# A change to a kernel

A Trainium2 kernel in raw Bass. Each change is traced through the code before it is run; then its result is given, and at the end why.

## The inputs

From the reference program:

~~~python
D_MODEL = 1024
BATCH = 1
SEQ = 512
DEPTH = 1
CONV_W = D_MODEL // 2
N_HEADS = 8
HEAD_DIM = (D_MODEL - CONV_W) // N_HEADS
ATTN_W = N_HEADS * HEAD_DIM
IN_COLS = 3 * CONV_W + 3 * ATTN_W
CONV_K = 3
D_FF = 2816
PLE_DIM = 256
DILATED_PAIRS = ((128, 1), (512, 4), (2048, 16))
BLOCK = 128
EPS = 1e-6
MIX_WIDTH = D_MODEL
A_HEADS = 4
A_DV = MIX_WIDTH // 2 // A_HEADS
A_DK = A_DV // 2
B_HEADS = 4
B_DV = MIX_WIDTH // 2 // B_HEADS
B_DK = B_DV // 2
A_QK = A_HEADS * A_DK
A_V = A_HEADS * A_DV
B_QK = B_HEADS * B_DK
B_V = B_HEADS * B_DV
GLA_RANK = 16
GLA_GATE_TEMP = 16.0
CONV_W_2 = 3
CHUNK = 64
IN_WIDTHS = (2 * A_QK, A_V, A_V, 4 * A_HEADS, B_QK, B_QK, B_V, B_V, 2 * GLA_RANK)
IN_COLS_2 = 2 * A_QK + A_V + A_V + 4 * A_HEADS + B_QK + B_QK + B_V + B_V + 2 * GLA_RANK
_drawn_inputs = setup_inputs
def setup_inputs(seed=0):
    out = dict(first_inputs(seed))
    for name, value in second_inputs(seed + 1).items():
        if name != "x":
            out[name + "_2"] = value
    return out
def setup_inputs(seed=0):
    import zlib
    import numpy as np
    out = dict(_drawn_inputs(seed))
    spreads = {}
    factors = {'conv_b': 7.12,
     'ffn_conv_b': 8.0,
     'g_ple': 6.096,
     'mlstm_conv_b_2': 4.954,
     'mlstm_norm_2': 3.201,
     'gla_b_2': 34.865,
     'ffn_conv_b_2': 6.084,
     'gla_norm_2': 5.644}
    for name, (base, spread) in spreads.items():
        noise = np.random.default_rng([zlib.crc32(name.encode()), seed]).standard_normal(out[name].shape)
        drawn = base * np.exp(spread * noise) if base else spread * noise
        out[name] = __import__('jax').numpy.asarray(drawn.astype(out[name].dtype))
    for name, factor in factors.items():
        out[name] = (out[name] * factor).astype(out[name].dtype)
    return out
~~~

## The kernel

This version passes the check below. Parts that the changes do not touch are left out, as marked.

~~~python
from contextlib import ExitStack
import concourse.bass as bass
from concourse import mybir
F32 = mybir.dt.float32
F32R = mybir.dt.float32r
ALU = mybir.AluOpType
ACT = mybir.ActivationFunctionType
P = 128
T = 512
NT = T // P
D = 1024
DK = D // P
DFF = 2816
FC = DFF // P
CW = 512
CK = CW // P
H1 = 8
HD = 64
H2 = 4
DV = 128
UW = 8 * P
NS = 6
EPS = 1e-6
# ... lines 24 to 27 left out
def _param_columns():
    at = 0
# ... lines 30 to 38 left out
class Stage:
    def __init__(self, sem, base):
        self.sem = sem
        self.base = base
UNITS = {}
def _unit_table():
    at = 0
# ... lines 46 to 52 stand in the diff
NU = _unit_table()
FRONT = ("q0", "k0", "v0", "v1", "v2", "v3", "q1", "k1", "c0", "c1", "c2", "c3", "q2", "c4", "k2", "c5", "c6",
         "c7", "c8", "c9", "c10", "c11", "q3", "k3")
PLACE = {name: i for i, name in enumerate(FRONT)}
DENSE = tuple(name for name in FRONT if name[0] != "v")
# ... lines 58 to 61 left out
DOWN_TILES = (6, 6, 5, 5)
FB = 3
WB = 4
def tokens(j, n=1):
    return slice(j * P, (j + n) * P)
def build(nc, dram, out):
    ctx = ExitStack()
    with ctx:
        base = [(nc.sbuf_base + 63) // 64 * 64]
        def put(name, shape, dt, at=None):
            size = 4
            for s in shape[1:]:
                size *= s
            if at is None:
                at = base[0]
                base[0] += (size + 31) // 32 * 32
            return nc.alloc_sbuf_tensor_at(name, shape, dt, offset=at)
        KB = 1024
        X = put("X", [P, DK, T], F32)
        S_at = base[0]
        SH = put("SH", [P, FC, T], F32R)
        SL = put("SL", [P, FC, T], F32R)
        A_at = base[0]
        AH = put("AH", [P, DK, T], F32R)
        AL = put("AL", [P, DK, T], F32R)
        WL_at = base[0]
        RAW = put("RAW", [P, NS, UW], F32)
        WL = put("WL", [P, NS, UW], F32R, WL_at)
        WH = put("WH", [P, NS, UW], F32R)
# ... lines 91 to 94 left out
        SQ = put("SQ", [P, 2, T], F32)
# ... lines 96 to 98 left out
        COL = put("COL", [P, 256], F32)
# ... lines 100 to 104 left out
        SEL_at = base[0]
# ... lines 106 to 129 left out
        PAIRS = NT * H1 // 2
        EARLY = 4
        RC, RCH = COL[:, 252:256], COL[:, 224:228]
        MX, NM, DEN, RD = (COL[:, 32 * i:32 * i + 32] for i in range(1, 5))
        YS = COL[:, 160:164]
        PIN = put("PIN", [P, 2, T], F32, TMP_at)
        PH = put("PH", [P, 2, T], F32R, TMP_at + 4 * KB)
        PL = put("PL", [P, 2, T], F32R, TMP_at)
# ... lines 138 to 142 left out
        YB = put("YB", [P, H2, T], F32, R + 8 * KB)
        AO = put("AO", [P, NT, CW], F32, R + 16 * KB)
        KQT = put("KQT", [P, 2, 2, T], F32, R + 24 * KB)
        XG = put("XG", [P, 2, T], F32, R + 32 * KB)
# ... lines 147 to 150 left out
        AK = put("AK", [P, 2, T], F32, R + 52 * KB)
        LVS = put("LVS", [P, 7, 2, T], F32, A_at)
        AQ = put("AQ", [P, 2, T], F32, A_at + 28 * KB)
        BR = put("BR", [P, H2, T], F32, A_at)
        NUM = put("NUM", [P, 2 * NT, DV + 1], F32, A_at + 17 * KB)
        YM = put("YM", [P, H2, T], F32, R + 24 * KB)
        TANH = (put("TANH0", [P, T], F32, R + 48 * KB), put("TANH1", [P, T], F32, R + 50 * KB))
        KQH = (put("KQH0", [P, 2, T], F32R, R + 24 * KB), put("KQH1", [P, 2, T], F32R, A_at + 8 * KB))
        AKL = put("AKL", [P, 2, T], F32R, R + 52 * KB)
        AQL = put("AQL", [P, 2, T], F32R, A_at + 28 * KB)
# ... lines 161 to 167 stand in the diff
        def sem(name):
            return ctx.enter_context(nc.semaphore(name))
        def prm(name, i=0, rows=slice(0, P)):
            return PRM[rows, PCOLS[name] + i:PCOLS[name] + i + 1]
        def at(t, i, j=0, per=1):
            return t[:, per * i + j, :]
        def prm_at(name, off, i, per, j):
            c = PCOLS[name] + off + j + per * i
            return PRM[:, c:c + 1]
        def ge(eng, s, v, more=0):
            if isinstance(s, Stage):
                s, more = s.sem, more + s.base
            eng.wait_ge(s, v + more)
        def wait(eng, s, i, per, v):
            if per * i + v > 0:
                ge(eng, s, per * i + v)
        CG = COL[:, 0:128].rearrange("p (t g r) -> p t g r", t=NT, g=4)
        BSS, MSS, DN, NRM = COL[:, 128:144], COL[:, 144:160], COL[:, 164:172], COL[:, 172:204]
        LOGS = (TMP[:, 0:2, :], AQ[:])
        MINS = (TMP[:, 2:4, :], AK[:])
# ... lines 188 to 199 left out
        EPS_C, EPS64_C, ONE_C = prm("eps", 0), prm("eps", 1), prm("eps", 2)
        s_raw = [sem(f"s_raw{i}") for i in range(NS)]
        s_hi = sem("s_hi")
        s_split = sem("s_split")
        s_used = sem("s_used")
        s_xin = [sem(f"s_xin{i}") for i in range(4)]
        s_prm = sem("s_prm")
        s_cst = sem("s_cst")
        s_bt = sem("s_bt")
# ... lines 209 to 225 stand in the diff
        s_v, s_rc, s_rcd = sem("s_v"), sem("s_rc"), sem("s_rcd")
        s_cuf, s_cx, s_c0, s_yc, s_ycsq, s_ycacc, s_ycms, s_ycsd, s_yn, s_yl = (
            sem(f"s_{w}") for w in ("cuf", "cx", "c0", "yc", "ycsq", "ycacc", "ycms", "ycsd", "yn", "yl"))
        s_s, s_sc, s_nm, s_e, s_pt, s_ptc, s_pv, s_ya, s_yss, s_yan, s_yt, s_yh = (
            sem(f"s_{w}") for w in ("s", "sc", "nm", "e", "pt", "ptc", "pv", "ya", "yss", "yan", "yt", "yh"))
        s_ynh = sem("s_ynh")
        FS = {"ffn": {}, "ffn2": {}}
        for w in ("pad", "t1", "ta", "t3", "act", "up", "h", "sh", "sl"):
            s_chunk = sem(f"s_ffn_{w}")
            FS["ffn"][w], FS["ffn2"][w] = Stage(s_chunk, 0), Stage(s_chunk, FC)
        s_pin, s_ph, s_pl, s_pgt, s_sg, s_pm, s_ppj, s_pp = (
# ... lines 237 to 244 left out
        s_firsthi, s_first, s_rsp, s_hsp, s_hbt, s_ycsp, s_ycb = (
            sem(f"s_{w}") for w in ("firsthi", "first", "rsp", "hsp", "hbt", "ycsp", "ycb"))
# ... lines 247 to 257 left out
            return NUM[:, m, :]
        HSUM, HROOT = (2, 7, 7, 7), (3, 2, 7, 7, 7, 7, 7, 7)
        HTILE = tuple(RQ[:, e % 4, :] for e in range(6)) + (SQ[:, 0, :], SQ[:, 1, :])
# ... lines 261 to 271 stand in the diff
        s_vb, s_aof, s_dd, s_ee, s_lv, s_gs, s_gb, s_sad, s_sao, s_go, s_oc, s_ybq = (
            sem(f"s_{w}") for w in ("vb", "aof", "dd", "ee", "lv", "gs", "gb", "sad", "sao", "go", "oc", "ybq"))
        s_apad, s_a1, s_a3, s_aqk, s_br, s_va, s_zero = (
            sem(f"s_{w}") for w in ("apad", "a1", "a3", "aqk", "br", "va", "zero"))
        s_bc, s_ms2, s_ad, s_w, s_sw, s_mo, s_hb, s_hf, s_hst, s_gn, s_y2t, s_y2h, s_y2l = (
            sem(f"s_{w}") for w in ("bc", "ms2", "ad", "w", "sw", "mo", "hb", "hf", "hst", "gn", "y2t",
# ... lines 278 to 287 stand in the diff
            def load_x(k):
                sp.dma_start(X[:, k:k + 2, :], dram["x"][:, k:k + 2, :]).then_inc(s_xin[k // 2], 16)
            sp.dma_start(RAW[:, 0, :], dram["w"][0]).then_inc(s_raw[0], 16)
            load_x(0)
            sp.dma_start(PRM[:], dram["params"]).then_inc(s_prm, 16)
            load_x(2)
            sp.dma_start(RAW[:, 1, :], dram["w"][1]).then_inc(s_raw[1], 16)
            load_x(4)
            load_x(6)
            sp.dma_start(CST[:], dram["consts"]).then_inc(s_cst, 16)
            for u in range(2, NU):
                slot, width = u % NS, width_of(u)
                if u >= NS:
                    sp.wait_ge(s_used, u - NS + 1)
# ... lines 302 to 311 stand in the diff
                slot, width = u % NS, width_of(u)
                if u >= NS:
                    pool.wait_ge(s_used, u - NS + 1)
                pool.wait_ge(s_raw[slot], 16 * (u // NS + 1))
                nc.gpsimd.tensor_scalar(WH[:, slot, 0:width], RAW[:, slot, 0:width], 1.0, 1.0, ALU.mult, ALU.mult
                                        ).then_inc(s_hi, 1)
                pool.wait_ge(s_hi, u + 1)
                nc.gpsimd.tensor_tensor(WL[:, slot, 0:width], RAW[:, slot, 0:width],
                                        WH[:, slot, 0:width].bitcast(F32), ALU.subtract).then_inc(s_split, 1)
# ... lines 321 to 324 left out
            for half in range(2):
                c = slice(half * UW // 2, (half + 1) * UW // 2)
                nc.gpsimd.tensor_scalar(WH[:, 0, c], RAW[:, 0, c], 1.0, 1.0, ALU.mult, ALU.mult
                                        ).then_inc(s_hi if half else s_firsthi, 1)
                pool.wait_ge(s_hi if half else s_firsthi, 1)
                nc.gpsimd.tensor_tensor(WL[:, 0, c], RAW[:, 0, c], WH[:, 0, c].bitcast(F32), ALU.subtract
                                        ).then_inc(s_split if half else s_first, 1)
# ... lines 332 to 336 left out
            pool.wait_ge(s_ql, H1)
# ... lines 338 to 345 left out
            for m in range(H2):
                pool.wait_ge(s_y2h, m + 1)
                nc.gpsimd.tensor_tensor(YL[:, H2 + m, :], BR[:, m, :], YH[:, H2 + m, :].bitcast(F32),
                                        ALU.subtract).then_inc(s_y2p, 1)
# ... lines 350 to 358 stand in the diff
                nc.tensor.matmul(o, lh, rh, start=start, stop=False)
                nc.tensor.matmul(o, lh, rl, start=False, stop=False)
                return nc.tensor.matmul(o, ll, rh, start=False, stop=stop)
            def ready(u):
                pe.wait_ge(s_split, u + 1)
            def col_tiles(u, slots, tiles, o, hi, lo, each=None, start=True, stop=True):
                s = u % NS
# ... lines 366 to 415 left out
            def root_columns(n):
                ge(pe, s_acc[n], DK - 1)
                for part, src in enumerate((ACC, SQ[:, 1, :])):
                    if part:
                        ge(pe, s_sq[n], DK)
                    for t in range(NT):
                        ins = nc.tensor.matmul(pb[6][:, t:t + 1], src[:, tokens(t)], INVD[:, 0:1],
                                               start=(part == 0 and t == 0), stop=(part == 1 and t == NT - 1),
                                               skip_group_check=True)
                ins.then_inc(s_ms[n].sem, 1)
            def root_broadcast(n):
                for t in range(NT):
                    if t < 2:
                        ge(pe, s_diag[n], t + 1)
                    else:
                        ge(pe, s_adiag[n], t - 1)
                    ins = nc.tensor.matmul(RSP[:, tokens(t)], INVD, DIAG[:, t, :], start=True, stop=True)
                ins.then_inc(s_bcast[n].sem, 1)
# ... lines 434 to 478 left out
                    ins = col_tiles(u, tiles, tiles, pb[u], AH, AL, s_gl["mix"], tiles[0] == 0, tiles[-1] == DK - 1)
# ... lines 480 to 496 left out
                    column_sums(pb[2], ACC, INVD[:, 0:1], 1).then_inc(s_ms["mix"].sem, 1)
# ... lines 498 to 542 left out
            def out_early(n):
                m, half = divmod(n, 2)
# ... lines 545 to 594 left out
            pe.wait_ge(s_sc, 2 * PAIRS)
# ... lines 596 to 614 left out
            for m in range(4, DK):
                u = uo + 4 + m // 2
                if m % 2 == 0:
# ... lines 618 to 624 stand in the diff
                        u = u0 + 2 * c + w
                        ready(u)
                        wait(pe, s, 0, 1, c - FB + 1)
                        col_unit(u, pb[2 * (c % FB) + w], AH, AL, each).then_inc(s_used, 1)
                        if root is not None and w == 0:
                            statistic(root)
                if f == "ffn2":
                    pe.wait_ge(s_mix, DK)
                    side_by_side(u0, range(4), AH, AL, (s_gh[norm], s_gl[norm]), {DK - 1: lambda: statistic(norm)})
                else:
                    ge(pe, s_x["ffn"], 4)
                    chunk(0, s_gl[norm])
# ... lines 637 to 646 stand in the diff
                        if q == 3 and m == 0:
                            ge(pe, S["sl"], FC)
                        ins = col_tiles(u, range(nt), range(k0, k0 + nt), pb[4 + m % 2], SH, SL,
                                        start=(q == 0), stop=(q == 3))
                        ins.then_inc(s_used, 1)
                        k0 += nt
# ... lines 653 to 659 stand in the diff
                ready(u)
                if m >= 4:
                    pe.wait_ge(s_pp, m - 3)
                ins = col_tiles(u, range(2 * (m % 4), 2 * (m % 4) + 2), range(2), pb[PBANK[m % 4]], PH, PL)
# ... lines 664 to 669 left out
            for m in range(DK):
# ... lines 671 to 676 left out
                col_unit(u, pb[m % 2], AH, AL, s_gl["ple"] if m == 0 else None).then_inc(s_used, 1)
# ... lines 678 to 837 left out
            def lstm_mix(n):
# ... lines 839 to 842 left out
                for d in range(2):
# ... lines 844 to 847 left out
                    for i in tiles:
# ... lines 849 to 851 left out
                        first = j == (0 if d == 0 else i) and m % 3 == 0
# ... lines 853 to 867 left out
            def turn_output(n):
# ... lines 869 to 879 left out
                src = YB[:, n, :] if n < H2 else YM[:, n - H2, :]
# ... lines 881 to 897 left out
            pe.wait_ge(s_bcc, 2 * H2)
            pe.wait_ge(s_yg, H2)
            u0 = UNITS["wo2"][0]
# ... lines 901 to 903 left out
            for q, k in enumerate(order):
# ... lines 905 to 910 left out
                for n in range(WB):
                    s = (u0 + n) % NS
                    ins = mm3(pb[n], WH[:, s, tokens(k)], WL[:, s, tokens(k)], YH[:, k, :], YL[:, k, :],
# ... lines 914 to 916 left out
            for m in range(WB, DK):
                ready(u0 + m)
                pe.wait_ge(s_mix, m - WB + 1)
# ... lines 920 to 928 stand in the diff
            def link(ins):
                n_ac[0] += 1
                ins.then_inc(s_ac, 1)
                act.wait_ge(s_ac, n_ac[0])
            A = nc.scalar.activation
            def norm_tile(n, gain, i, per, j, hi, x=None, split=True):
                src = at(X, i, j, per) if x is None else x
                if split:
                    wait(act, s_x[n], i, per, j + 1)
                    A(at(hi, i, j, per), src, ACT.Copy, scale=prm_at(gain, 0, i, per, j)).then_inc(s_gh[n].sem, 1)
                wait(act, s_acc[n], i, per, j - 1)
                A(SQ[:, j % 2, :], src, ACT.Square).then_inc(s_sq[n].sem, 1)
            def root_of_columns(n):
                ge(act, s_ms[n], 1)
                A(RCOL, pb[6][:, 0:NT], ACT.Sqrt, bias=prm("eps", 3), scale=2.0 ** -20).then_inc(s_sd[n].sem, 1)
                ge(act, s_rs[n], 1)
                for t in range(2, NT):
                    A(DIAG[:, t, :], IDENT, ACT.Copy, scale=RCOL[:, t:t + 1]).then_inc(s_adiag[n].sem, 1)
            def norm_root(n, bank=6):
                ge(act, s_ms[n], 1)
                A(RS[:], pb[bank], ACT.Sqrt, bias=EPS_C).then_inc(s_sd[n].sem, 1)
# ... lines 950 to 959 left out
                A(SQ[:, k % 2, :], X[:, k, :], ACT.Square).then_inc(s_sq["mix"].sem, 1)
# ... lines 961 to 963 left out
            A(RS[:], pb[3], ACT.Copy).then_inc(s_sd["mix"].sem, 1)
# ... lines 965 to 971 left out
            def column_roots(ht):
                if ht:
                    act.wait_ge(s_hsp, 2 * ht)
                for e in (2 * ht, 2 * ht + 1):
                    act.wait_ge(s_hms, 2 * ht + 2)
                    q, c = e % 2 == 0, slice(8 * (e % 2), 8 * (e % 2) + 8)
                    A(HCOL[:, c], pb[HSUM[ht]][:, c], ACT.Sqrt, bias=EPS64_C if q else EPS_C,
                      scale=1.0 if q else 1.0 / HD).then_inc(s_hsd, 1)
# ... lines 980 to 1085 left out
            for b in range(CK):
                A(YH[:, CK + b, :], pb[4 + b], ACT.Copy, scale=prm("g_oa", b)).then_inc(s_yh, 1)
            def x_tiles(n, gain, hi):
                for m in range(DK):
                    norm_tile(n, gain, m // 2, 2, m % 2, hi)
            for m in range(DK):
                ge(act, s_x["ffn"], m + 1)
                A(AH[:, m, :], X[:, m, :], ACT.Copy, scale=prm("g_ffn", m)).then_inc(s_gh["ffn"].sem, 1)
            for m in range(DK):
# ... lines 1095 to 1101 stand in the diff
                    wait(act, S["pad"], i, 2, j + 1)
                    wait(act, S["h"], i, 2, j - 1)
                    A(TMP[:, j, :], PAD[:, j, 0:T], ACT.Identity, bias=prm_at("fcb" + sfx, 0, i, 2, j),
                      scale=prm_at("fcw" + sfx, 0, i, 2, j)).then_inc(S["t1"].sem, 1)
                    wait(act, S["t3"], i, 2, j + 1)
                    A(TMP[:, j, :], TMP[:, j, :], func).then_inc(S["act"].sem, 1)
                    wait(act, S["h"], i, 2, j + 1)
                    A(at(SH, i, j, 2), TMP[:, 2 + j, :], ACT.Copy).then_inc(S["sh"].sem, 1)
# ... lines 1110 to 1135 stand in the diff
                else:
                    act.wait_ge(s_ppj, m - m // 4 + 1)
                A(PP[:, m, :], pb[PBANK[m % 4]], ACT.Copy).then_inc(s_pp, 1)
                if m == 3:
                    norm_root("ple")
                    act.dma_start(SEL[64:96, 0:H2 * P], dram["gla_w"]).then_inc(s_sel, 16)
            for m in range(DK + 2):
# ... lines 1143 to 1147 left out
                if m >= 2:
                    act.wait_ge(s_pm, 2 * (m - 1))
                    A(X[:, m - 2, :], pb[SBANK[(m - 2) % 4]], ACT.Copy).then_inc(s_x["mix2"].sem, 1)
                    norm_tile("mix2", "pre2", (m - 2) // 2, 2, m % 2, GH)
            norm_root("mix2", 2)
            A(RC, pb[3][:, 0:NT], ACT.Sqrt, bias=EPS_C).then_inc(s_rcd, 1)
            act.dma_start(LM[:], dram["masks"]).then_inc(s_lm, 16)
            for d in range(2):
                act.dma_start(SEL[64 * d:64 * d + 40, d * H2 * P:(d + 1) * H2 * P],
                              dram["selectors"][40 * d:40 * d + 40, :]).then_inc(s_zero, 16)
            act.dma_start(NEG[:], dram["negmask"]).then_inc(s_zero, 16)
            def gate_abs(g):
                act.wait_ge(s_gm, g + 1)
                A(LOGS[g // 2][:, g % 2, :], pb[2 + g % 2], ACT.Abs, bias=prm("glab", g)).then_inc(s_gr, 1)
# ... lines 1162 to 1206 left out
            def conv_first_tap(m):
                dst = (AQ if m < 2 else AK)[:, m % 2, :]
                act.wait_ge(s_apad, m + 1)
                A(dst, conv_source(m), ACT.Identity, bias=prm("mcb", m), scale=prm("mcw", 4 + m)).then_inc(s_a1, 1)
            def conv_gate(m):
                dst = (AQ if m < 2 else AK)[:, m % 2, :]
# ... lines 1213 to 1278 left out
            for t in range(NT):
# ... lines 1280 to 1283 left out
                A(VA[:, t, :, 0:DV], pb[VBANK[t]].rearrange("p (h c) -> p h c", h=H2), ACT.Copy,
                  scale=RC[:, t:t + 1]).then_inc(s_va, 1)
# ... lines 1286 to 1321 left out
            for n in range(NT * H2 + 1):
# ... lines 1323 to 1340 left out
                if n and n % NT == 0 and n < NT * H2:
# ... lines 1342 to 1345 left out
                    for b, c in ((0, 3), (1, 3), (2, 2)):
                        A(NUM[:, 3 * b:3 * b + c, :].rearrange("p q c -> p (q c)"),
                          PS[:, 4 + b, 0:c * (DV + 1)], ACT.Copy).then_inc(s_num, 1)
                if n % NT == 2 and n > NT:
                    scaled_states(n // NT - 1)
                if n in (5, 11):
                    m = 2 if n == 5 else 3
                    act.wait_ge(s_brr, m + 1)
                    A(TANH[m - 2][:], BR[:, m, :], ACT.Tanh, scale=0.5).then_inc(s_br, 1)
                if n == 7:
                    act.wait_ge(s_ybq, 1)
                    A(BSS[:, 0:8], BSS[:, 0:8], ACT.Sqrt, bias=EPS_C, scale=1.0 / DV)
                    A(BSS[:, 8:16], BSS[:, 8:16], ACT.Sqrt, bias=prm("eps", 4), scale=4.0 / DV).then_inc(s_gn, 1)
# ... lines 1359 to 1362 left out
            A(MSS, MSS, ACT.Sqrt, bias=EPS_C, scale=1.0 / DV).then_inc(s_gn, 1)
            high_turned(range(0, H2))
            for m in range(DK):
                act.wait_ge(s_used, UNITS["wo2"][0] + m + 1)
                norm_tile("post", None, m // 2, 2, m % 2, None, x=pb[m % WB], split=False)
# ... lines 1368 to 1378 stand in the diff
            n_vc = [0]
            def link(ins):
                n_vc[0] += 1
                ins.then_inc(s_vc, 1)
                dve.wait_ge(s_vc, n_vc[0])
            def low(n, gain, i, per, j, hi, lo):
                wait(dve, s_gh[n], i, per, j + 1)
                V_.scalar_tensor_tensor(at(lo, i, j, per), at(X, i, j, per), prm_at(gain, 0, i, per, j),
                                        at(hi, i, j, per).bitcast(F32), ALU.mult, ALU.subtract
                                        ).then_inc(s_gl[n].sem, 1)
            def add_square(n, i, per, j):
                wait(dve, s_sq[n], i, per, j + 1)
                if i == 0 and j == 0:
                    V_.tensor_copy(ACC[:], SQ[:, 0, :]).then_inc(s_acc[n].sem, 1)
                else:
                    wait(dve, s_acc[n], i, per, j)
                    V_.tensor_tensor(ACC[:], ACC[:], SQ[:, j % 2, :], ALU.add).then_inc(s_acc[n].sem, 1)
# ... lines 1396 to 1399 left out
            def column_reciprocal(n):
                ge(dve, s_sd[n], 1)
                V_.reciprocal(RCOL, RCOL).then_inc(s_rs[n].sem, 1)
                ge(dve, s_rs[n], 1)
                for t in range(2):
                    V_.tensor_scalar(DIAG[:, t, :], IDENT, RCOL[:, t:t + 1], None, ALU.mult
                                     ).then_inc(s_diag[n].sem, 1)
# ... lines 1407 to 1424 left out
            spread(RQ[:, 3, :], RC, NT).then_inc(s_rs["mix"].sem, 1)
# ... lines 1426 to 1499 left out
            for n in range(PAIRS + 2):
# ... lines 1501 to 1569 left out
                if n in (12, 13, 14, 16):
# ... lines 1571 to 1575 left out
                    V_.tensor_tensor(X[:, EARLY + m, :], X[:, EARLY + m, :], pb[1 - m % 2], ALU.add).then_inc(s_xw, 1)
# ... lines 1577 to 1585 left out
            for i in range(NT):
                V_.tensor_scalar(YA[:, i, :], YA[:, i, :], YS[:, i:i + 1], None, ALU.mult).then_inc(s_yan, 1)
            for b in range(CK):
                dve.wait_ge(s_yh, b + 1)
                V_.scalar_tensor_tensor(YL[:, CK + b, :], pb[4 + b], prm("g_oa", b),
                                        YH[:, CK + b, :].bitcast(F32), ALU.mult, ALU.subtract).then_inc(s_yl, 1)
            for m in range(DK):
                if m >= EARLY and m % 2 == 0:
                    dve.wait_ge(s_wod, (m - EARLY) // 2 + 1)
                else:
                    dve.wait_ge(s_used, UNITS["wo"][0] + 5 + m // 2)
                if m >= EARLY:
                    dve.wait_ge(s_xw, m - EARLY + 1)
                V_.tensor_tensor(X[:, m, :], X[:, m, :], pb[WOB[m]], ALU.add).then_inc(s_x["ffn"].sem, 1)
                if m:
                    low("ffn", "g_ffn", (m - 1) // 2, 2, (m - 1) % 2, AH, AL)
# ... lines 1602 to 1608 stand in the diff
                def up(i, j):
                    wait(dve, s_used, i, 4, u0 + 2 * j + 2)
                    wait(dve, S["sl"], i, 2, j - 1)
                    V_.tensor_tensor(TMP[:, 2 + j, :], pb[2 * ((2 * i + j) % FB) + 1], RS[:], ALU.mult).then_inc(S["up"].sem, 1)
                def chunk(i, j):
                    wait(dve, s_used, i, 4, u0 + 2 * j + 1)
                    wait(dve, S["t3"], i, 2, j - 1)
                    V_.tensor_tensor(PAD[:, j, o:o + T], pb[2 * ((2 * i + j) % FB)], RS[:], ALU.mult).then_inc(S["pad"].sem, 1)
                    if i == 0:
                        up(i, j)
                    wait(dve, S["t1"], i, 2, j + 1)
                    wait(dve, S["pad"], i, 2, j + 1)
                    t = TMP[:, j, :]
                    V_.scalar_tensor_tensor(t, PAD[:, j, 1:T + 1], prm_at("fcw" + sfx, FC, i, 2, j), t,
                                            ALU.mult, ALU.add).then_inc(S["ta"].sem, 1)
                    wait(dve, S["ta"], i, 2, j + 1)
                    V_.scalar_tensor_tensor(t, PAD[:, j, 2:T + 2], prm_at("fcw" + sfx, 2 * FC, i, 2, j), t,
                                            ALU.mult, ALU.add).then_inc(S["t3"].sem, 1)
                    if i:
                        up(i, j)
                    wait(dve, S["act"], i, 2, j + 1)
                    wait(dve, S["up"], i, 2, j + 1)
                    V_.tensor_tensor(TMP[:, 2 + j, :], TMP[:, j, :], TMP[:, 2 + j, :], ALU.mult
                                     ).then_inc(S["h"].sem, 1)
                    wait(dve, S["sh"], i, 2, j + 1)
                    V_.tensor_tensor(at(SL, i, j, 2), TMP[:, 2 + j, :], at(SH, i, j, 2).bitcast(F32),
# ... lines 1635 to 1658 stand in the diff
                V_.scalar_tensor_tensor(GL[:, m, :], pb[SBANK[m % 4]], prm("pre2", m), GH[:, m, :].bitcast(F32),
                                        ALU.mult, ALU.subtract).then_inc(s_gl["mix2"].sem, 1)
            dve.wait_ge(s_pp, DK)
            for m in range(DK + 2):
                if m < DK:
                    dve.wait_ge(s_used, UNITS["pgate"][0] + m + 1)
# ... lines 1665 to 1667 left out
                if 1 <= m <= DK:
# ... lines 1669 to 1672 left out
                    V_.tensor_tensor(pb[SBANK[n % 4]], pb[SBANK[n % 4]], X[:, n, :], ALU.add).then_inc(s_pm, 1)
# ... lines 1674 to 1679 left out
            dve.wait_ge(s_used, UNITS["small"][0] + 1)
            V_.tensor_tensor(SQ[:, 0, :], pb[1], RS[:], ALU.mult).then_inc(s_row, 1)
# ... lines 1682 to 1709 left out
            def cumulated(g):
# ... lines 1711 to 1715 left out
                c, low, log = XG[:, d, :], MINS[p][:, d, :], LOGS[p][:, d, :]
# ... lines 1717 to 1758 left out
            def conv_tapped(m):
                dst, x = (AQ if m < 2 else AK)[:, m % 2, :], conv_source(m)
# ... lines 1761 to 1956 left out
            column_reciprocal("post")
            ge(dve, s_bcast["post"], 1)
            for m in range(DK):
                dve.wait_ge(s_mix, m + 1)
                link(V_.tensor_tensor(MIX[:, m, :], MIX[:, m, :], RSP, ALU.mult))
                V_.tensor_tensor(X[:, m, :], X[:, m, :], MIX[:, m, :], ALU.add).then_inc(s_x["ffn2"].sem, 1)
                if m:
                    low("ffn2", "fpre2", (m - 1) // 2, 2, (m - 1) % 2, AH, AL)
# ... lines 1965 to 1978 stand in the diff
    consts[:, 0] = np.eye(P)
    consts[:, 1] = 1.0 / D
    consts[:, 2] = r[:, None] // HD == r[None] // HD
# ... lines 1982 to 1984 left out
    slopes = 2.0 ** -(8.0 * np.arange(1, H1 + 1) / H1)
    bias = (log[:, None] - slopes[None, :, None] * np.maximum(dist, 0)[:, None]).astype(np.float32)
    masks = np.zeros((P, 7, HD), np.float32)
# ... lines 1988 to 1991 left out
    sel = np.zeros((2, 40, H2, P), np.float32)
    for h in range(H2):
        sel[0, h, h] = sel[0, 32 + h, h] = -1.0
        sel[1, H2 + h, h] = sel[1, 32 + H2 + h, h] = -1.0
    neg = np.zeros((P, 2, P), np.float32)
# ... lines 1997 to 2007 left out
def _down_units(np, w):
    k, c = w.shape
    v = w.reshape(k // P, P, c // P, P).transpose(2, 1, 0, 3)
    out = np.zeros((c // P * 4, P, UW), w.dtype)
    a = 0
    for q, n in enumerate(DOWN_TILES):
        out[q::4, :, 0:n * P] = v[:, :, a:a + n].reshape(c // P, P, n * P)
        a += n
    return out
def _layout(np, a):
# ... lines 2018 to 2021 left out
    gate_up = lambda x, y: np.stack([_column_units(np, x), _column_units(np, y)], axis=1).reshape(2 * FC, P, UW)
# ... lines 2023 to 2031 left out
    front = {"q": _column_units(np, wq), "k": _column_units(np, wk), "v": _row_units(np, wv), "c": conv}
    w = np.concatenate([
        np.stack([front[name[0]][int(name[1:])] for name in FRONT]), _half_units(np, g("w_out")),
# ... lines 2035 to 2041 stand in the diff
    prm = np.zeros((P, NPRM), np.float32)
    def put(name, v, rows=slice(0, P)):
        prm[rows, PCOLS[name]:PCOLS[name] + v.shape[1]] = v
    cols = lambda v: v.reshape(-1, P).T
    taps = lambda v: np.concatenate([cols(x) for x in v], axis=1)
    put("eps", np.repeat(np.array([[EPS, HD * EPS, 1.0, EPS * 2.0 ** -20, 4.0 * EPS]], np.float32), P, axis=0))
    for name, src in (("g_mix", "g_mix"), ("g_ffn", "g_ffn"), ("g_ple", "g_ple"), ("pre2", "norm_mix_pre_2"),
# ... lines 2049 to 2053 left out
    for name, src in (("cw", "conv_w"), ("mcw", "mlstm_conv_w_2"), ("fcw", "ffn_conv_w"), ("fcw2", "ffn_conv_w_2")):
# ... lines 2055 to 2061 left out
    return w, gw.reshape(32, H2 * P), prm
def kernel(**inputs):
    import numpy as np
    import concourse.bacc as bacc
    from concourse.bass_utils import run_bass_kernel_spmd
    a = {k: np.asarray(v) for k, v in inputs.items()}
    w, gw, prm = _layout(np, a)
# ... lines 2069 to 2080 stand in the diff
~~~

## The check

Each version is built for the chip and then run in the instruction-level simulator with its race detector on. The run must end, and the outputs must be finite and agree with the reference within bounds. A version can fail by a data race, a semaphore race, a deadlock, NaN or inf, wrong values, a read of memory that it has not written, or a refusal by the build. The simulator fills memory that was never written with NaN and refuses most reads of bytes that still belong to an earlier tile.

## Change 1, to the kernel above

~~~diff
--- before.py
+++ after.py
@@ -46,7 +46,7 @@
     for name, n in (("front", 24), ("wo", 8), ("ffn", 2 * FC), ("down", 32),
                     ("pproj", 2), ("pgate", 8),
                     ("bva", 2), ("small", 1), ("k0", 1), ("bvb", 1), ("q0", 1), ("bvc", 1), ("ao", 4), ("kq1", 2), ("aq", 2), ("ak", 2), ("av", 4), ("br", 4),
-                    ("wo2", 8), ("ffn2", 2 * FC), ("down2", 32)):
+                    ("wo2", 8), ("ffn2", 2 * FC), ("down2", FC)):
         UNITS[name] = (at, n)
         at += n
     return at
@@ -161,7 +161,10 @@
         ROWS = put("ROWS", [P, 4, T], F32, VA_at)
         WT = put("WT", [P, 3, 2, T], F32, R + 32 * KB)
         MIX = put("MIX", [P, DK, T], F32, S_at + 32 * KB)
-        MIX2 = put("MIX2", [P, DK, T], F32, A_at)
+        FX = put("FX", [P, NT, D], F32, A_at)
+        XT = put("XT", [P, NT, D], F32, A_at + 16 * KB)
+        FG = put("FG", [P, D], F32, SEL_at)
+        FSS, FRT = COL[:, 228:236], COL[:, 236:240]
         PS = ctx.enter_context(nc.psum_tensor("PS", [P, 8, T], F32))
         CUMP = PS[:, 2:4, :]
         pb = [PS[:, i, :] for i in range(8)]
@@ -209,17 +212,17 @@
         s_out = sem("s_out")
         s_vc = sem("s_vc")
         s_ac = sem("s_ac")
-        ALL = ("mix", "ffn", "ple", "mix2", "post", "ffn2", "fpost")
-        SPLIT = tuple(n for n in ALL if n not in ("post", "fpost"))
-        LAST = ("post", "fpost")
+        ALL = ("mix", "ffn", "ple", "mix2", "post", "ffn2")
+        SPLIT = tuple(n for n in ALL if n != "post")
+        LAST = ("post",)
         def stages(w, names, per, fewer=()):
             s, counts = sem(f"s_{w}"), [per - (n in fewer) for n in names]
             return {n: Stage(s, sum(counts[:i])) for i, n in enumerate(names)}
-        s_x = stages("x", ("ffn", "ple", "mix2", "ffn2", "fpost"), DK)
+        s_x = stages("x", ("ffn", "ple", "mix2", "ffn2"), DK)
         s_gh, s_gl = stages("gh", SPLIT, DK), stages("gl", SPLIT, DK)
         s_sq, s_acc = stages("sq", ALL, DK), stages("acc", ALL, DK, LAST)
         s_diag, s_bcast = stages("diag", LAST, 2), stages("bcast", LAST, 1)
-        s_adiag, s_xpool = stages("adiag", LAST, 2), sem("s_xpool")
+        s_adiag = stages("adiag", LAST, 2)
         RCOL, DIAG, RSP = COL[:, 248:252], RS.rearrange("p (t c) -> p t c", t=NT), pb[7]
         s_ms, s_sd, s_rs = stages("ms", ALL, 1), stages("sd", ALL, 1), stages("rs", ALL, 1)
         s_z, s_zsq, s_hms, s_hsd, s_qk = (sem(f"s_{w}") for w in ("z", "zsq", "hms", "hsd", "qk"))
@@ -261,11 +264,14 @@
         HCOL, CCOL = COL[:, 204:220], COL[:, 220:224]
         CONV = pb[0]
         TBANK = (7, 0, 1, 7, 4, 5, 6, 7)
-        s_mn = sem("s_mn")
-        OWN = 4
+        s_fin, s_fout, s_fg = sem("s_fin"), sem("s_fout"), sem("s_fg")
+        s_fsq, s_frt = Stage(s_yss, NT), Stage(s_e, 2 * PAIRS)
+        s_fgm, s_fbias, s_frc, s_xt = Stage(s_ya, PAIRS), Stage(s_yan, NT), Stage(s_nm, 2 * PAIRS), Stage(s_qk, H1)
+        HELD = 4
+        LEAVE = (3, 1, 2, 0)
         PBANK = (2, 3, 7, 1)
         SBANK = (6, 7, 2, 3)
-        s_mix, s_mix2, s_bcc = sem("s_mix"), sem("s_mix2"), sem("s_bcc")
+        s_mix, s_bcc = sem("s_mix"), sem("s_bcc")
         (s_sel, s_row, s_rw8, s_gabs, s_stk, s_stt, s_cols, s_dup, s_msk, s_gpr, s_lax, s_xg, s_lm) = (
             sem(f"s_{w}") for w in ("sel", "row", "rw8", "gabs", "stk", "stt", "cols", "dup", "msk", "gpr", "lax",
                                       "xg", "lm"))
@@ -278,10 +284,9 @@
                                       "y2h", "y2l"))
         block = ctx.enter_context(nc.Block())
         def width_of(u):
-            for name in ("down", "down2"):
-                first = UNITS[name][0]
-                if first <= u < first + 32:
-                    return DOWN_TILES[(u - first) % 4] * P
+            first = UNITS["down"][0]
+            if first <= u < first + 32:
+                return DOWN_TILES[(u - first) % 4] * P
             return UW
         @block.sync
         def _(sp):
@@ -302,10 +307,13 @@
                 sp.dma_start(RAW[:, slot, 0:width], dram["w"][u, :, 0:width]).then_inc(s_raw[slot], 16)
                 if u == NS:
                     sp.dma_start(BT[:], dram["bias"]).then_inc(s_bt, 16)
-            for k in range(OWN):
-                ge(sp, s_x["fpost"], k + 1)
-                sp.dma_start(out[:, k, :], X[:, k, :]).then_inc(s_out, 16)
-            sp.wait_ge(s_out, 16 * DK)
+                if u == UNITS["ffn2"][0] + NS:
+                    sp.wait_ge(s_bc, H2)
+                    sp.dma_start(FG[:], dram["final_gain"]).then_inc(s_fg, 16)
+            for q, t in enumerate(LEAVE):
+                sp.wait_ge(s_fout, 2 * q + 1)
+                sp.dma_start(out[:, t, 0:T], FX[:, t, 0:T]).then_inc(s_out, 16)
+            sp.wait_ge(s_out, 16 * 2 * NT)
         @block.gpsimd
         def _(pool):
             def split(u):
@@ -350,9 +358,6 @@
             pool.wait_ge(s_ym, H2)
             split_range(UNITS["wo2"][0] + 4, UNITS["ffn2"][0] + NS)
             split_range(UNITS["ffn2"][0] + NS, NU)
-            for m in range(OWN, DK):
-                pool.wait_ge(s_mn, m - OWN + 1)
-                nc.gpsimd.tensor_tensor(X[:, m, :], X[:, m, :], MIX2[:, m, :], ALU.add).then_inc(s_xpool, 1)
         @block.tensor
         def _(pe):
             def mm3(o, lh, ll, rh, rl, start, stop):
@@ -618,7 +623,7 @@
                     ready(u)
                 out_tiles(u, m % 2, range(CK, DK), CK, pb[WOB[m]], True, True).then_inc(
                     s_used if m % 2 else s_wod, 1)
-            def ffn(f, norm, down, free):
+            def ffn(f, norm):
                 S, u0 = FS[f], UNITS[f][0]
                 def chunk(c, each=None, root=None):
                     for w, s in enumerate((S["pad"], S["up"])):
@@ -637,10 +642,11 @@
                     chunk(1, None, norm)
                 for c in range(2, FC):
                     chunk(c)
-                u0 = UNITS[down][0]
+            def down_columns():
+                S, u0 = FS["ffn"], UNITS["down"][0]
                 def down_tile(m):
                     k0 = 0
-                    wait(pe, free, 0, 1, m - 1)
+                    wait(pe, s_x["ple"], 0, 1, m - 1)
                     for q, nt in enumerate(DOWN_TILES):
                         u = u0 + 4 * m + q
                         ready(u)
@@ -653,7 +659,8 @@
                 ge(pe, S["sl"], FC - 1)
                 for m in range(DK):
                     down_tile(m)
-            ffn("ffn", "ffn", "down", s_x["ple"])
+            ffn("ffn", "ffn")
+            down_columns()
             pe.wait_ge(s_pl, 2)
             for m in range(DK):
                 u = UNITS["pproj"][0] + m // 4
@@ -920,9 +927,30 @@
                 col_unit(u0 + m, pb[m % WB], YH, YL).then_inc(s_used, 1)
             root_columns("post")
             root_broadcast("post")
-            ffn("ffn2", "ffn2", "down2", s_mix2)
-            root_columns("fpost")
-            root_broadcast("fpost")
+            ffn("ffn2", "ffn2")
+            def down_rows():
+                S, u0 = FS["ffn2"], UNITS["down2"][0]
+                def block(k, t, half):
+                    s, c = (u0 + k) % NS, slice(half * T, (half + 1) * T)
+                    return mm3(pb[2 * t + half], SH[:, k, tokens(t)], SL[:, k, tokens(t)], WH[:, s, c], WL[:, s, c],
+                               k == 0, k == FC - 1)
+                ge(pe, S["sl"], FC - HELD)
+                for k in range(FC - HELD):
+                    ready(u0 + k)
+                    for t in LEAVE:
+                        if k == 0 and t != LEAVE[0]:
+                            ge(pe, S["up"], FC - FB + LEAVE.index(t))
+                        for half in range(2):
+                            ins = block(k, t, half)
+                    ins.then_inc(s_used, 1)
+                ge(pe, S["sl"], FC)
+                ready(u0 + FC - 1)
+                for t in LEAVE:
+                    for half in range(2):
+                        for k in range(FC - HELD, FC):
+                            ins = block(k, t, half)
+                        ins.then_inc(s_fin, 1)
+            down_rows()
         @block.scalar
         def _(act):
             n_ac = [0]
@@ -1095,7 +1123,7 @@
                 if m >= 2:
                     ge(act, s_acc["ffn"], m - 1)
                 A(SQ[:, m % 2, :], X[:, m, :], ACT.Square).then_inc(s_sq["ffn"].sem, 1)
-            def ffn(f, norm, func, down):
+            def ffn(f, norm, func):
                 S = FS[f]
                 norm_root(norm)
                 def chunk(i, j):
@@ -1110,26 +1138,16 @@
                 sfx = "" if f == "ffn" else "2"
                 for c in range(FC):
                     chunk(c // 2, c % 2)
-                u0 = UNITS[down][0]
-                if f == "ffn":
-                    ge(act, S["sl"], FC)
-                    act.dma_start(PIN[:], dram["p"]).then_inc(s_pin, 16)
-                    act.wait_ge(s_pin, 16)
-                    for q in range(2):
-                        A(PH[:, q, :], PIN[:, q, :], ACT.Copy).then_inc(s_ph, 1)
-                def tile(i, j):
-                    if f == "ffn":
-                        norm_tile("ple", "g_ple", i, 2, j, AH)
-                    else:
-                        if i == 0 and j == 0:
-                            A(COL[:, 247:248], EPS_C, ACT.Sqrt)
-                        wait(act, s_used, i, 8, u0 + 4 * (j + 1))
-                        norm_tile("fpost", None, i, 2, j, None, x=pb[4 + j], split=False)
-                        A(at(MIX2, i, j, 2), pb[4 + j], ACT.Copy, scale=prm_at("fpost2", 0, i, 2, j)
-                          ).then_inc(s_mix2, 1)
+            def down_columns():
+                ge(act, FS["ffn"]["sl"], FC)
+                act.dma_start(PIN[:], dram["p"]).then_inc(s_pin, 16)
+                act.wait_ge(s_pin, 16)
+                for q in range(2):
+                    A(PH[:, q, :], PIN[:, q, :], ACT.Copy).then_inc(s_ph, 1)
                 for m in range(DK):
-                    tile(m // 2, m % 2)
-            ffn("ffn", "ffn", ACT.Silu, "down")
+                    norm_tile("ple", "g_ple", m // 2, 2, m % 2, AH)
+            ffn("ffn", "ffn", ACT.Silu)
+            down_columns()
             for m in range(DK):
                 if m % 4 == 3:
                     act.wait_ge(s_used, UNITS["pproj"][0] + m // 4 + 1)
@@ -1368,11 +1386,19 @@
                 A(MIX[:, m, :], pb[m % WB], ACT.Copy, scale=prm("post2", m)).then_inc(s_mix, 1)
             root_of_columns("post")
             x_tiles("ffn2", "fpre2", AH)
-            ffn("ffn2", "ffn2", ACT.Gelu_apprx_tanh, "down2")
-            root_of_columns("fpost")
-            for m in range(OWN, DK):
-                act.wait_ge(s_xpool, m - OWN + 1)
-                act.dma_start(out[:, m, :], X[:, m, :]).then_inc(s_out, 16)
+            ffn("ffn2", "ffn2", ACT.Gelu_apprx_tanh)
+            A(COL[:, 247:248], EPS_C, ACT.Sqrt)
+            for q, t in enumerate(LEAVE):
+                for half in range(2):
+                    act.wait_ge(s_fin, 2 * q + half + 1)
+                    A(SQ[:, half, :], pb[2 * t + half], ACT.Square,
+                      accum_out=FSS[:, 2 * t + half:2 * t + half + 1]).then_inc(s_fsq.sem, 1)
+                ge(act, s_fsq, 2 * q + 2)
+                ge(act, s_fbias, q + 1)
+                A(FRT[:, t:t + 1], FSS[:, 2 * t + 1:2 * t + 2], ACT.Sqrt, bias=FSS[:, 2 * t:2 * t + 1],
+                  scale=1.0 / D).then_inc(s_frt.sem, 1)
+                act.wait_ge(s_fout, 2 * q + 2)
+                act.dma_start(out[:, t, T:D], FX[:, t, T:D]).then_inc(s_out, 16)
         @block.vector
         def _(dve):
             V_ = nc.vector
@@ -1602,7 +1628,7 @@
             low("ffn", "g_ffn", 3, 2, 1, AH, AL)
             for m in range(DK):
                 add_square("ffn", m // 2, 2, m % 2)
-            def ffn(f, norm, down):
+            def ffn(f, norm):
                 S, u0 = FS[f], UNITS[f][0]
                 sfx, o = ("", 2) if f == "ffn" else ("2", 1)
                 norm_reciprocal(norm)
@@ -1635,24 +1661,20 @@
                                      ALU.subtract).then_inc(S["sl"].sem, 1)
                 for c in range(FC):
                     chunk(c // 2, c % 2)
-                u0 = UNITS[down][0]
-                if f == "ffn":
-                    for q in range(2):
-                        dve.wait_ge(s_ph, q + 1)
-                        V_.tensor_tensor(PL[:, q, :], PIN[:, q, :], PH[:, q, :].bitcast(F32), ALU.subtract
-                                         ).then_inc(s_pl, 1)
-                def tile(i, j):
-                    if f == "ffn":
-                        wait(dve, s_used, i, 8, u0 + 4 * (j + 1))
-                        V_.tensor_tensor(at(X, i, j, 2), at(X, i, j, 2), pb[4 + j], ALU.add
-                                         ).then_inc(s_x["ple"].sem, 1)
-                        low("ple", "g_ple", i, 2, j, AH, AL)
-                        add_square("ple", i, 2, j)
-                    elif i < 3 or j == 0:
-                        add_square("fpost", i, 2, j)
+            def down_columns():
+                u0 = UNITS["down"][0]
+                for q in range(2):
+                    dve.wait_ge(s_ph, q + 1)
+                    V_.tensor_tensor(PL[:, q, :], PIN[:, q, :], PH[:, q, :].bitcast(F32), ALU.subtract
+                                     ).then_inc(s_pl, 1)
                 for m in range(DK):
-                    tile(m // 2, m % 2)
-            ffn("ffn", "ffn", "down")
+                    i, j = m // 2, m % 2
+                    wait(dve, s_used, i, 8, u0 + 4 * (j + 1))
+                    V_.tensor_tensor(at(X, i, j, 2), at(X, i, j, 2), pb[4 + j], ALU.add).then_inc(s_x["ple"].sem, 1)
+                    low("ple", "g_ple", i, 2, j, AH, AL)
+                    add_square("ple", i, 2, j)
+            ffn("ffn", "ffn")
+            down_columns()
             norm_reciprocal("ple")
             def gl_low(m):
                 ge(dve, s_gh["mix2"], m + 1)
@@ -1965,14 +1987,35 @@
                     add_square("ffn2", (m - 1) // 2, 2, (m - 1) % 2)
             add_square("ffn2", 3, 2, 1)
             low("ffn2", "fpre2", 3, 2, 1, AH, AL)
-            ffn("ffn2", "ffn2", "down2")
-            column_reciprocal("fpost")
-            ge(dve, s_bcast["fpost"], 1)
-            dve.wait_ge(s_mix2, DK)
-            for m in range(OWN):
-                V_.tensor_tensor(MIX2[:, OWN + m, :], MIX2[:, OWN + m, :], RSP, ALU.mult).then_inc(s_mn, 1)
-                link(V_.tensor_tensor(pb[m], MIX2[:, m, :], RSP, ALU.mult))
-                V_.tensor_tensor(X[:, m, :], X[:, m, :], pb[m], ALU.add).then_inc(s_x["fpost"].sem, 1)
+            ffn("ffn2", "ffn2")
+            dve.wait_ge(s_used, UNITS["down2"][0])
+            for qd in range(4):
+                for qt in range(4):
+                    src = X[32 * qd:32 * qd + 32, :, :].rearrange("p k (t q r) -> p k t q r", t=NT, q=4)[:, :, :, qt, :]
+                    dst = XT[32 * qt:32 * qt + 32, :, :].rearrange("p t (k q c) -> p k t q c", k=DK, q=4)[
+                        :, :, :, qd, :]
+                    ins = V_.transpose(dst, src)
+            ins.then_inc(s_xt.sem, 1)
+            ge(dve, s_xt, 1)
+            dve.wait_ge(s_fg, 16)
+            for q, t in enumerate(LEAVE):
+                for half in range(2):
+                    c = slice(half * T, (half + 1) * T)
+                    dve.wait_ge(s_fin, 2 * q + half + 1)
+                    V_.tensor_tensor(FX[:, t, c], pb[2 * t + half], FG[:, c], ALU.mult).then_inc(s_fgm.sem, 1)
+                    if half == 0:
+                        ge(dve, s_fsq, 2 * q + 1)
+                        b = FSS[:, 2 * t:2 * t + 1]
+                        V_.tensor_scalar(b, b, 1.0 / D, EPS, ALU.mult, ALU.add).then_inc(s_fbias.sem, 1)
+                ge(dve, s_frt, q + 1)
+                r = FRT[:, t:t + 1]
+                V_.reciprocal(r, r).then_inc(s_frc.sem, 1)
+                ge(dve, s_frc, q + 1)
+                ge(dve, s_fgm, 2 * q + 2)
+                for half in range(2):
+                    c = slice(half * T, (half + 1) * T)
+                    V_.scalar_tensor_tensor(FX[:, t, c], FX[:, t, c], r, XT[:, t, c], ALU.mult, ALU.add
+                                            ).then_inc(s_fout, 1)
 def _masks(np):
     r = np.arange(P)
     consts = np.zeros((P, 3, P), np.float32)
@@ -2035,7 +2078,7 @@
         gate_up(g("w_gate"), g("w_up")), _down_units(np, g("w_down")), proj, _column_units(np, g("w_ple_gate")),
         ubv[0:2], _column_units(np, small), ubk[0:1], ubv[2:3], ubq[0:1], ubv[3:4], _row_units(np, ao), ubk[1:2],
         ubq[1:2], uaqk[0:2], uaqk[2:4], _row_units(np, av), _column_units(np, br), _column_units(np, g("w_out_2")),
-        gate_up(g("ffn_w_gate_2"), g("ffn_w_up_2")), _down_units(np, g("ffn_w_down_2"))], axis=0)
+        gate_up(g("ffn_w_gate_2"), g("ffn_w_up_2")), g("ffn_w_down_2").reshape(FC, P, UW)], axis=0)
     gw = np.zeros((32, 2, 2, P), w2.dtype)
     for d in range(2):
         gw[16 * d:16 * d + 16, :, d] = g("gla_w2_2")[d].reshape(16, 2, P)
@@ -2069,12 +2112,13 @@
     consts, bias, masks, sel, neg = _masks(np)
     tiles = lambda v: np.ascontiguousarray(v.T.reshape(-1, P, T).transpose(1, 0, 2))
     arrays = {"x": tiles(a["x"][0]), "p": tiles(a["p"][0, 0]), "w": w, "gla_w": gw, "params": prm,
-              "consts": consts, "bias": bias, "masks": masks, "selectors": sel, "negmask": neg}
+              "consts": consts, "bias": bias, "masks": masks, "selectors": sel, "negmask": neg,
+              "final_gain": np.broadcast_to(a["norm_ffn_post_2"][0], (P, D))}
     arrays = {k: np.ascontiguousarray(v) for k, v in arrays.items()}
     nc = bacc.Bacc("TRN2", target_bir_lowering=False, num_devices=1, dynamic_dma_scratch_size=1024)
     dram = {k: nc.dram_tensor(f"in_{k}", v.shape, F32, kind="ExternalInput").ap() for k, v in arrays.items()}
-    out = nc.dram_tensor("out", (P, DK, T), F32, kind="ExternalOutput").ap()
+    out = nc.dram_tensor("out", (P, NT, D), F32, kind="ExternalOutput").ap()
     build(nc, dram, out)
     r = run_bass_kernel_spmd(nc, [{f"in_{k}": v for k, v in arrays.items()}], core_ids=[0])
     y = r.results[0]["out"]
-    return y.transpose(1, 0, 2).reshape(D, T).T.reshape(1, T, D)
+    return y.transpose(1, 0, 2).reshape(1, T, D)
~~~

### Trace

1. Hunks, in order.
- `down2` shrinks from 32 units to `FC` = 22.
- `MIX2` goes. New: `FX` at `A_at`, `XT` at `A_at + 16 KB`, `FG` at `SEL_at`, `FSS`/`FRT` in `COL[:, 228:240]`.
- The "fpost" stages and `s_xpool` go.
- New `s_fin`, `s_fout`, `s_fg`; six stages reuse `s_yss`, `s_e`, `s_ya`, `s_yan`, `s_nm`, `s_qk`.
- `width_of`: `down2` units get `UW`.
- Sync: load of `FG`, four stores of `FX[:, t, 0:T]`, final wait 128.
- GpSimd: the final add goes.
- TensorE: `ffn` is split; `down_rows` fills all 8 banks.
- ScalarE: `Square` with `accum_out`, `Sqrt`, stores of the second halves.
- VectorE: 16 transposes `X` to `XT`, gain, reciprocal, final add.
- Host: weights reshaped `(FC, P, UW)`, `out` is `(P, NT, D)`.

2. Space. `FX` and `XT` are 4 × 1024 × 4 = 16 KiB each and cover `AH` and `AL` exactly. `FG` is 4 KiB at `SEL_at`; `SEL` spans at least 2·H2·P = 1024 columns by its loads, so `FG` fits. `FSS` (228:236) and `FRT` (236:240) lie between `RCH` (224:228) and column 247.

3. Weight ring. Does TensorE wait for a unit that cannot load? `u0 + k` increments `s_used` for k = 0..17, bringing it to u0+18. The last unit u0+21 needs `s_used >= u - NS + 1` = u0+16, met. The held units u0+18..21 take four different slots of six. `ready(u0 + FC - 1)` covers all four, since `s_split` counts units on one engine. The ring cannot stall.

4. Banks at k = 0. Chunk c uses banks 2(c%3) and 2(c%3)+1: chunk 19 has 2,3; chunk 20 has 4,5; chunk 21 has 0,1.
- t = 1 (banks 2,3): waits `up >= 19 + 1` = 20, so chunk 19 is read.
- t = 2 (banks 4,5): `up >= 21`, chunk 20.
- t = 0 (banks 0,1): `up >= 22`, chunk 21.
- The `pad` read of each even bank precedes `up`, with `wait(dve, S["pad"], ...)` between for i > 0.
- t = 3 (banks 6,7): bank 7 (`RSP`) was last read by linked multiplies, bank 6 by `norm_root("ffn2")`, whose root feeds every chunk. `ge(pe, S["sl"], 18)` lies behind both.
Each bank holds one group with `start` at k = 0, so no written-bits are cleared mid-group.

5. `SH`/`SL` reads. k ≤ 17 needs `sl >= 18`; k = 18..21 follows `ge(pe, S["sl"], FC)`. `SL` waits on `sh`, so `SH` is covered. `lhsT` is `[128 ff, 128 tokens]`, `rhs` is `[128 ff, 512]`, so the output is tokens × 512 fp32, one bank. `mm3` forms hi·hi, hi·lo, lo·hi with swapped roles, the same sum.

6. `XT` and `FX` over `AL` and `AH`. TensorE's last read of these is in unit u0−1; `dve.wait_ge(s_used, UNITS["down2"][0])` closes it. The transposes read `X`, last written by VectorE many waits earlier. The source element (32qd+p, k, t, qt, r) goes to partition 32qt+r, column k·128+32qd+p of tile t, which is the right transpose if blocks pair in (k, t) order, and both views are ordered `p k t`. Each operand has three free dimensions and starts on a multiple of 32. The Trainium skill does not say whether the builder's `transpose` takes such views, so this stays open. Only the last of 16 increments `s_xt`; the base `H1` depends on lines left out.

7. `FG` over `SEL`. The load waits `s_bc >= H2`; the increments of `s_bc` and the last `SEL` reads are left out. The sync queue has also passed `s_used >= ffn2 + 1`, so earlier matmuls have completed. The reader has `dve.wait_ge(s_fg, 16)`.

8. The readers of `pb[2 * t + half]`. Trip q = 0, t = 3, half = 0, bank 6:
- TensorE ends the group and raises `s_fin` to 1.
- ScalarE: `act.wait_ge(s_fin, 2 * q + half + 1)`, then `A(SQ[:, half, :], pb[2 * t + half], ACT.Square, accum_out=...)`.
- VectorE: `dve.wait_ge(s_fin, 2 * q + half + 1)`, then `V_.tensor_tensor(FX[:, t, c], pb[2 * t + half], FG[:, c], ALU.mult)`.
Does anything order the two reads? `ge(dve, s_fsq, 2 * q + 1)` stands after the multiply, not before it. ScalarE waits on nothing from VectorE before `Square`; `s_fbias` is awaited only after both squares. For half = 1 (bank 7), VectorE has seen `s_fsq >= 1` only, which covers bank 6, and ScalarE goes straight to `s_fin >= 2`. At q = 3, t = 0, VectorE has `s_frt >= 3`, which covers trip 2, and both engines again start on bank 0 at `s_fin >= 7`. Both read all 128 partitions. The Trainium skill, "PSUM — Partial Sum Buffer", states that two engines on the same bank and quadrant at once collide, a ScalarE read against a VectorE read included. All eight banks have this unordered pair, released by the same increment. This is a PSUM bank conflict.

9. Did the removed code have such a pair? There ScalarE alone read `pb[4 + j]`, and VectorE read `SQ` and `RSP` behind `s_sq` and `s_bcast`. The shared read comes with the change.

10. Writes of `SQ[:, half, :]` across trips: `ge(act, s_fsq, 2 * q + 2)` separates trip q from q+1. `FSS[:, 2t]` passes from ScalarE to VectorE by `s_fsq`, and back by `s_fbias`. `Sqrt` gives sqrt(ss1/D + ss0/D + EPS), the right root. `FRT` is ordered by `s_frt` and `s_frc`; the rewrite of `FX` follows `ge(dve, s_fgm, 2 * q + 2)`.

11. Stage bases. `s_yan` gets NT = 4 increments in the printed loop, matching `Stage(s_yan, NT)`. The counts of `s_yss`, `s_e`, `s_ya`, `s_nm` are in lines left out.

12. Stores. Sync waits `s_fout >= 2q+1` for half 0, ScalarE `2q+2` for half 1, with only VectorE incrementing. Eight stores × 16 = 128 = `16 * 2 * NT`; the one wait is on the full count. Cycle check for trip q: `fsq` → `fbias` → `frt` → `frc` → `fout`, and ScalarE's next square comes after `fout`, while VectorE's `fout` needs nothing of trip q+1. No cycle forms. `out[p, t, :]` is token 128t+p, matching the host transpose.

13. Weighing. Ring, values and stores close on printed lines; the counts do too, except the `s_bc` count of step 7 and the stage bases of steps 6 and 11, which rest on lines left out. The transposes' legality is open and would come first, at build, but no printed line shows a refusal. The fault that follows from printed lines is step 8: ScalarE and VectorE read one PSUM bank with no order between them on any schedule, first at bank 6. The forecast is a data race by bank conflict.

Verdict before the run: it fails with a data race (chance of passing: 27 in 100).

### Result

The version failed with a data race.

~~~text
PsumBankConflict: PSUM bank conflict (core 0): Activation READ(PS) and the earlier DVE READ(PS) both use PSUM bank 6, partitions 0-31, and nothing orders them: the earlier instruction is DVE instruction #913 and engine Activation is only synchronized with DVE instructions through #896.
Prior Instruction I-11561 : DVE TensorTensor wait:S[s_fin]>=1 out=[dt.float32@FX_116_set+3072:[[4096, 128], [1, 512]]] in=[dt.float32@PS_set+3072:[[4096, 128], [1, 512]], dt.float32@FG_118_set:[[1024, 128], [1, 512]]] op=AluOpType.mult  update:S[s_ya]++1
Current Instruction I-9530 : ACT Activation wait:S[s_fin]>=1 out=[dt.float32@SQ_60_set:[[1024, 128], [1, 512]], dt.float32@COL_64_set+234:[[256, 128], [1, 1]]] in=[dt.float32@PS_set+3072:[[4096, 128], [1, 512]], 0, 1, 0] func=ActivationFunctionType.Square  update:S[s_yss]++1
~~~

## Trying a fix

Step 8 found this: instruction #913 multiplies from bank 6 under `s_fin` >= 1 while ScalarE's `Square` reads bank 6 under that same wait, ScalarE knowing VectorE only through #896. Each multiply needs the square's increment first, for both halves; moving `ge(dve, s_fsq, ...)` ahead orders all eight banks.

~~~diff
--- before.py
+++ after.py
@@ -2003,7 +2003,7 @@
                     c = slice(half * T, (half + 1) * T)
                     dve.wait_ge(s_fin, 2 * q + half + 1)
+                    ge(dve, s_fsq, 2 * q + half + 1)
                     V_.tensor_tensor(FX[:, t, c], pb[2 * t + half], FG[:, c], ALU.mult).then_inc(s_fgm.sem, 1)
                     if half == 0:
-                        ge(dve, s_fsq, 2 * q + 1)
                         b = FSS[:, 2 * t:2 * t + 1]
                         V_.tensor_scalar(b, b, 1.0 / D, EPS, ALU.mult, ALU.add).then_inc(s_fbias.sem, 1)
~~~

Each multiply now follows the `Square` of its own bank, so no bank has two unordered readers. No cycle forms: ScalarE issues both squares of a trip before it awaits `s_fbias`, and the bias needs only the first square. No count changes. Remaining risks are the stage base `NT` of `s_fsq` and the other reused bases, which rest on left-out lines, and the unchecked values of the `XT` transposes. The single order fault weighs more. Chance of passing: 85 in 100.

The patched version passed the check.

The pass confirms that waiting for each bank's `Square` removes the conflict; the patched version was not run on a chip. The patch cures the fault and gives up only the overlap of both readers on one bank. "Each multiply needs the square's increment first" is too strong: the reverse order would separate the reads too. The kept `s_fin` wait is redundant. The stage bases rest on left-out lines; they hold in this check.

## Why change 1 failed

The rule, from the Trainium skill, "PSUM — Partial Sum Buffer": two engines may not access one bank and quadrant at once, reads included. Before the change ScalarE made both reads of `pb[4 + j]` in its own queue, and VectorE worked from `SQ` behind `s_sq`. On a chip, overlapping reads would raise `PSUM_COLLISION`, status 1004, and mostly return wrong data (not run for this kernel).

The trace in hindsight. Step 8 decided it, with the right pair of instructions and bank 6. One clause of it is too wide: "ScalarE waits on nothing from VectorE before `Square`". ScalarE does wait on `S["h"]` in `ffn`, and from the second trip on it has waited on `s_fbias` and `s_fout` of the trip before. None of these waits covers the multiply on the same bank.

The patched version keeps the 16 transposes, so the doubt of step 6 about the builder closes: the views build, and the outputs agree in the simulator. It also keeps the `FG` load behind `s_bc` (step 7) and the stage bases (steps 6 and 11), which rested on left-out lines; its pass closes them for the check, not for the chip. In step 4, bank 6 rested on a `statistic` body and VectorE lines that are left out. The conflicts on the other seven banks follow from the same lines, but no run showed them one by one, since the message names bank 6 only.

To carry over. When a change lets a second engine read or write a PSUM bank in the same quadrant, check that one access starts only after the other has completed, by a direct wait or through a chain of waits. Two waits on the producer's semaphore order each reader after the matmul but not against each other.
